# A change to a kernel

A Trainium2 kernel in Tile. Each change is traced through the code before it is run; then its result is given, and at the end why.

## The inputs

From the reference program:

~~~python
D_MODEL = 1024
BATCH = 1
SEQ = 256
DEPTH = 2
EPS = 1e-6
D_FF = 4 * D_MODEL
CONV_CH = D_MODEL // 2
CONV_WIDTH = 31
ATTN_HEAD_DIM = 64
ATTN_HEADS = (D_MODEL // 2) // ATTN_HEAD_DIM
ATTN_WIDTH = ATTN_HEADS * ATTN_HEAD_DIM
MOBA_BLOCK = 256
MOBA_TOP_K = 3
MOBA_Q_CHUNK = 32
AB_IN_WIDTH = 2 * CONV_CH + 3 * ATTN_WIDTH
AB_OUT_WIDTH = CONV_CH + ATTN_WIDTH
LRU_WIDTH = D_MODEL
LRU_HEADS = 8
LRU_BLOCK = LRU_WIDTH // LRU_HEADS
LRU_CONV_WIDTH = 4
LRU_C = 8.0
N_EVEN = (DEPTH + 1) // 2
N_ODD = DEPTH // 2
kernel_name = "hybrid_conformer_moba_rglru_block"
_drawn_inputs = setup_inputs
def setup_inputs(seed: int = 0) -> dict:
    key = jax.random.key(seed)
    ks = iter(jax.random.split(key, 32))
    f32 = jnp.float32
    def nrm(shape, fan_in):
        return jax.random.normal(next(ks), shape, f32) * (fan_in ** -0.5)
    def gain(shape):
        return 1.0 + 0.02 * jax.random.normal(next(ks), shape, f32)
    def bias(shape):
        return 0.01 * jax.random.normal(next(ks), shape, f32)
    x = jax.random.normal(next(ks), (BATCH, SEQ, D_MODEL), f32)
    a_c = jax.random.uniform(next(ks), (N_ODD, LRU_WIDTH), f32, 0.9, 0.999)
    a_base = a_c ** (1.0 / LRU_C)
    lam = jnp.log(a_base) - jnp.log1p(-a_base)
    return {
        "x": x,
        "mix_norm": gain((DEPTH, D_MODEL)),
        "mlp_norm": gain((DEPTH, D_MODEL)),
        "w_up": nrm((DEPTH, D_MODEL, D_FF), D_MODEL),
        "w_down": nrm((DEPTH, D_FF, D_MODEL), D_FF),
        "ab_w_in": nrm((N_EVEN, D_MODEL, AB_IN_WIDTH), D_MODEL),
        "ab_conv_w": nrm((N_EVEN, CONV_WIDTH, CONV_CH), CONV_WIDTH),
        "ab_ln_g": gain((N_EVEN, CONV_CH)),
        "ab_ln_b": bias((N_EVEN, CONV_CH)),
        "ab_w_out": nrm((N_EVEN, AB_OUT_WIDTH, D_MODEL), AB_OUT_WIDTH),
        "c_w_in": nrm((N_ODD, D_MODEL, 2 * LRU_WIDTH), D_MODEL),
        "c_conv_w": nrm((N_ODD, LRU_CONV_WIDTH, LRU_WIDTH), LRU_CONV_WIDTH),
        "c_conv_b": bias((N_ODD, LRU_WIDTH)),
        "c_w_r": nrm((N_ODD, LRU_HEADS, LRU_BLOCK, LRU_BLOCK), LRU_BLOCK),
        "c_b_r": bias((N_ODD, LRU_HEADS, LRU_BLOCK)),
        "c_w_i": nrm((N_ODD, LRU_HEADS, LRU_BLOCK, LRU_BLOCK), LRU_BLOCK),
        "c_b_i": bias((N_ODD, LRU_HEADS, LRU_BLOCK)),
        "c_lambda": lam,
        "c_w_out": nrm((N_ODD, LRU_WIDTH, D_MODEL), LRU_WIDTH),
        "final_norm": gain((D_MODEL,)),
    }
def setup_inputs(seed=0):
    import zlib
    import numpy as np
    out = dict(_drawn_inputs(seed))
    spreads = {}
    factors = {'mix_norm': 2.85,
     'ab_ln_g': 14.1,
     'ab_ln_b': 27.884,
     'c_conv_b': 23.405,
     'c_b_r': 64.0,
     'c_b_i': 81.824,
     'final_norm': 23.476,
     'mlp_norm': 5.207}
    for name, (base, spread) in spreads.items():
        noise = np.random.default_rng([zlib.crc32(name.encode()), seed]).standard_normal(out[name].shape)
        drawn = base * np.exp(spread * noise) if base else spread * noise
        out[name] = __import__('jax').numpy.asarray(drawn.astype(out[name].dtype))
    for name, factor in factors.items():
        out[name] = (out[name] * factor).astype(out[name].dtype)
    return out
~~~

## The kernel

This version passes the check below. Parts that the changes do not touch are left out, as marked.

~~~python
import concourse.bass as bass
import concourse.tile as tile
from concourse import mybir
from concourse._compat import with_exitstack
from concourse.masks import make_identity
F32 = mybir.dt.float32
F32R = mybir.dt.float32r
AF = mybir.ActivationFunctionType
OP = mybir.AluOpType
P = 128
S = 256
D = 1024
KD = D // P
NF = 4096 // P
CONVW = 31
EPS = 1e-6
BIG = 1e30
NRAW = 4
NSPL = 8
ARENA = 10496
WARM, XP, SIDE = 10, 4, (0, 0, 0, 0)
SETS = {AF.Sigmoid: "sigmoid", AF.Exp: "exp", AF.Tanh: "exp", AF.Sqrt: "sqrt", AF.Silu: "silu",
        AF.Gelu_apprx_tanh: "gelu"}
LAT = {"VV": 0.127, "AA": 0.143, "GG": 0.102, "VA": 0.128, "AV": 0.142, "VG": 0.155, "GV": 0.075, "AG": 0.17,
       "GA": 0.075, "TV": 0.196, "TA": 0.197, "VT": 0.26, "AT": 0.28, "GT": 0.26, "TT": 0.0}
FREE = 0.08
PAUSE, RISE = 1.0, 3.6
SWITCH, LOAD = 10.0, 1.3
LIFTS = {"weights": -2.0, "ln": 2.0}
ROUNDS = 10
DMA_START, DMA_DONE, DMA_RATE = 1.7, 1.0, 360e3
class Op:
    __slots__ = ("n", "engs", "calls", "cost", "preds", "succs", "raw", "func", "size", "rank", "left", "ready",
                 "start", "end", "eng", "lift")
class Plan:
    def __init__(self, nc):
        self.nc = nc
        self.ops = []
        self.seen = {}
        self.name = None
        self.engines = {"V": nc.vector, "A": nc.scalar, "G": nc.gpsimd, "T": nc.tensor, "S": nc.sync}
    @staticmethod
    def span(ap):
        if str(ap.space).endswith(bass.MemoryType.DRAM):
            return None
        psum = str(ap.space).endswith(bass.MemoryType.PSUM)
        dims = list(ap.ap)
        pitch, parts = dims[0]
        off = ap.offset
        p0 = off // pitch if pitch else 0
        lo = off % pitch if pitch else off
        hi = lo + sum(abs(s) * (n - 1) for s, n in dims[1:]) + 1
        return (ap.tensor.name, psum, p0, p0 + parts, lo, hi)
    def add(self, engs, calls, outs, ins, cost, func=None, size=0, after=()):
        o = Op()
        o.n, o.engs, o.calls, o.cost, o.func, o.size = len(self.ops), engs, calls, cost, func, size
        o.preds, o.raw, o.succs = set(), set(), []
        o.lift = LIFTS.get(self.name, 0.0) if engs != "T" else 0.0
        for aps, write in ((ins, False), (outs, True)):
            for ap in aps:
                sp = self.span(ap)
                if sp is None:
                    continue
                name, psum, p0, p1, lo, hi = sp
                rec = self.seen.setdefault(name, [])
                keep = []
                for a in rec:
                    q, qw, qe, a0, a1, b0, b1 = a
                    if psum:
                        hit = write or qw or qe != engs or len(engs) > 1
                        if hit and q != o.n:
                            o.preds.add(q)
                            if qw and not write:
                                o.raw.add(q)
                        if write and not qw and hit and p0 <= a0 and p1 >= a1:
                            continue
                        keep.append(a)
                        continue
                    over = a0 < p1 and p0 < a1 and b0 < hi and lo < b1
                    if over and (write or qw) and q != o.n:
                        o.preds.add(q)
                        if qw and not write:
                            o.raw.add(q)
                    if write and p0 <= a0 and p1 >= a1 and lo <= b0 and hi >= b1 and q != o.n:
                        continue
                    keep.append(a)
                if psum:
                    if engs == "T" and write:
                        keep = [a for a in keep if not (a[1] and a[2] == "T")]
                        keep.append((o.n, True, "T", 0, 128, 0, 512))
                    else:
                        keep = [a for a in keep if not (a[0] in o.preds and a[2] != "T")]
                        keep.append((o.n, write, engs, 0, 128, 0, 512))
                else:
                    keep.append((o.n, write, engs, p0, p1, lo, hi))
                self.seen[name] = keep
        for q in after:
            o.preds.add(q.n)
        o.preds.discard(o.n)
        self.ops.append(o)
        return o
    def schedule(self):
        for o in self.ops:
            for q in o.preds:
                self.ops[q].succs.append(o)
        nxt = None
        for o in reversed(self.ops):
            t = max((s.rank + self.lat(o, s) for s in o.succs), default=0.0)
            if o.engs == "T":
                t = max(t, nxt.rank if nxt else 0.0)
                nxt = o
            c = DMA_START + o.size / DMA_RATE if o.engs == "S" else min(o.cost.values())
            o.rank = t + c
        best = None
        for o in self.ops:
            o.rank += o.lift
        for _ in range(ROUNDS):
            end, order = self.forward()
            if best is None or end < best[0]:
                best = (end, [(o, o.eng, o.start) for o in order])
            self.backward()
            for o in self.ops:
                o.rank += o.lift
        self.order = best[1]
    @staticmethod
    def pick(c, now, key):
        return max((o for o in c if o.ready <= now + 1e-9), key=key)
    def switch(self, o, e):
        s = SETS.get(o.func) if e == "A" else None
        return s is not None and s != self.table and not (o.func == AF.Tanh and self.table)
    def begin(self, count):
        self.free = {e: 0.0 for e in "VAGTS"}
        self.cand = {e: [] for e in "VAGTS"}
        self.table = None
        for o in self.ops:
            o.ready, o.left = 0.0, count(o)
    def first(self, dmas):
        best = None
        for e in "TAVGS":
            c = self.cand[e]
            if e == "S":
                c = dmas[:1] if dmas and dmas[0].left == 0 else []
            if c:
                t = max(self.free[e], min(o.ready for o in c))
                if best is None or t < best[0]:
                    best = (t, e, c)
        return best
    def forward(self):
# ... lines 149 to 156 left out
        while len(order) < len(self.ops):
            now, e, c = self.first(dmas)
            o = self.pick(c, now, lambda o: (o.rank - SWITCH * self.switch(o, e), -o.n))
            if e == "G" and len(o.engs) > 1:
                wait = sum(q.cost["V"] for q in cand["V"] if q.engs == "V" and q.ready <= now and q.rank >= o.rank)
                if max(free["V"], now) + wait + o.cost["V"] < now + o.cost["G"]:
                    alone = [q for q in c if len(q.engs) == 1 and q.ready <= now + 1e-9]
                    if not alone:
# ... lines 165 to 194 left out
        return max(o.end for o in order), order
    def backward(self):
# ... lines 197 to 202 left out
        for _ in self.ops:
# ... lines 204 to 216 left out
            cand[e].remove(o)
            for q in o.preds:
                q = self.ops[q]
                q.ready = max(q.ready, o.rank + self.lat(q, o, q.eng, e))
                q.left -= 1
                if not q.left:
                    cand[q.eng].append(q)
    @staticmethod
    def lat(a, b, ea=None, eb=None):
        ea, eb = ea or a.engs[0], eb or b.engs
        if ea == "S":
            return DMA_DONE
        if a.n not in b.raw:
            return 0.0 if ea == eb else FREE
        return LAT.get(ea + eb[0], 0.2)
    def part(self, f):
        def g(*a, **k):
            was, self.name = self.name, f.__name__
            r = f(*a, **k)
            self.name = was
            return r
        return g
    def emit(self):
        self.schedule()
        done = []
        for o, eng, start in self.order:
            o.eng, o.start = eng, start
            r = []
            for method, a, k in o.calls:
                if callable(method):
                    r.append(method(self.engines[o.eng]))
                else:
                    r.append(getattr(self.engines[o.eng], method)(*a, **k))
            done.append((o, r))
        return done
def fsize(ap):
    n = 1
    for d in ap.shape[1:]:
        n *= d
    return n
def is_psum(ap):
    return str(ap.space).endswith(bass.MemoryType.PSUM)
@with_exitstack
def hybrid_trunk(ctx, tc, x, mix_norm, mlp_norm, w_up, w_down, ab_w_in, ab_conv_w, ab_ln_g, ab_ln_b,
                 ab_w_out, c_w_in, c_conv_w, c_conv_b, c_w_r, c_b_r, c_w_i, c_b_i, c_lambda,
                 c_w_out, final_norm, out):
    nc = tc.nc
    plan = Plan(nc)
    sb = ctx.enter_context(tc.tile_pool(name="sb", bufs=1))
    psum = ctx.enter_context(tc.tile_pool(name="psum", bufs=1, space=bass.MemoryType.PSUM))
    ctx.enter_context(tc.manual_schedule())
    def tl(name, shape=(P, S), dt=F32):
        return sb.tile(list(shape), dt, name=name)
    def isap(v):
        return hasattr(v, "ap") and hasattr(v, "tensor")
    def act(out, in_, func, scale=1.0, bias=None, accum=None):
        kw = {}
        ins = [in_]
        c = 0.05 if is_psum(in_) else 0.092
        c += fsize(in_) * 0.000833
        for n, v in (("scale", scale), ("bias", bias)):
            if isap(v):
                ins.append(v)
                c += 0.093
            if v is not None:
                kw[n] = v
        outs = [out]
        if accum is not None:
            kw["accum_out"] = accum
            outs.append(accum)
            c += 0.093
        return plan.add("A", [("activation", (out, in_, func), kw)], outs, ins, {"A": c}, func)
    def vcost(n, fast=False, ap=False):
        return 0.066 + n * (0.00052 if fast else 0.001042) + ((0.105 if fast else 0.062) if ap else 0.0)
    def tt(out, a, b, op, engs="V"):
        n = fsize(out)
        cost = {}
        if "V" in engs:
            cost["V"] = vcost(n)
        if "G" in engs:
            cost["G"] = 0.135 + n * 0.0021
        return plan.add(engs, [("tensor_tensor", (out, a, b), {"op": op})], [out], [a, b], cost)
    def stt(out, a, s, b, op0, op1):
        ins = [a, b] + ([s] if isap(s) else [])
        return plan.add("V", [("scalar_tensor_tensor", (out, a, s, b), {"op0": op0, "op1": op1})], [out], ins,
                        {"V": vcost(fsize(out), ap=isap(s))})
    def ts(out, a, s1, s2, op0, op1=None):
        ins = [a] + [s for s in (s1, s2) if isap(s)]
        kw = {"op0": op0}
        if op1 is not None:
            kw["op1"] = op1
        return plan.add("V", [("tensor_scalar", (out, a, s1, s2), kw)], [out], ins,
                        {"V": vcost(fsize(out), fast=not is_psum(a), ap=len(ins) > 1)})
    def copy(out, a):
        return plan.add("V", [("tensor_copy", (out, a), {})], [out], [a], {"V": vcost(fsize(out), not is_psum(a))})
    def move(out, a, scale=None):
        n, ap, far = fsize(out), scale is not None, not is_psum(a)
        def go(e):
            if e is nc.scalar:
                return e.activation(out, a, AF.Copy, **({"scale": scale} if ap else {}))
            return e.tensor_scalar(out, a, scale, None, op0=OP.mult) if ap else e.tensor_copy(out, a)
        return plan.add("VA", [(go, (), {})], [out], [a] + ([scale] if ap else []),
                        {"V": vcost(n, far, ap), "A": (0.092 if far else 0.05) + n * 0.000833 + 0.093 * ap}, AF.Copy)
    def ttr(out, a, b, scale, init, op0, op1, accum):
        return plan.add("V", [("tensor_tensor_reduce", (out, a, b, scale, init), {"op0": op0, "op1": op1, "accum_out": accum})],
                        [out, accum], [a, b], {"V": vcost(fsize(out)) + 0.01})
    def recip(out, a):
        return plan.add("V", [("reciprocal", (out, a), {})], [out], [a], {"V": 0.063 + fsize(out) * 0.00625})
    def scan(out, a, b):
        return plan.add("V", [("tensor_tensor_scan", (out, a, b, 0.0), {"op0": OP.mult, "op1": OP.add})], [out], [a, b],
                        {"V": 0.063 + fsize(out) * 0.00104})
    def memset(out, v, engs="G"):
        return plan.add(engs, [("memset", (out, v), {})], [out], [], {engs: 0.1 + fsize(out) * 0.0005})
    def mms(items, after=()):
        calls, outs, ins, c = [], [], [], 0.0
        for o, l, r, st, sp in items:
            calls.append(("matmul", (o,), {"lhsT": l, "rhs": r, "start": st, "stop": sp, "skip_group_check": True}))
            outs.append(o)
            ins += [l, r]
            c += max(fsize(r) / 2400.0, 0.0533) * (1 if l.dtype == F32R else 4) + 0.003
        return plan.add("T", calls, outs[:1], ins, {"T": c}, after=after)
    def transposes(items):
        calls = [("transpose", (o, i, d), {}) for o, i, d in items]
        return plan.add("T", calls, [items[0][0]], [i for _, i, _ in items] + [items[0][2]],
                        {"T": 0.109 * len(items)})
    def dma(out, in_, size):
        return plan.add("S", [("dma_start", (out, in_), {})], [out], [in_], {"S": 0.0}, size=size)
    ident = tl("ident", (P, P))
    identr = tl("identr", (P, P), F32R)
    ones = tl("ones", (P, P))
    pcol = tl("pcol", (P, P))
    wcol = tl("wcol", (P, P))
    eps_t = tl("eps", (P, 1))
    qs = tl("qs", (P, 4))
    tiny = tl("tiny", (P, 64))
    raws = [tl(f"raw{i}", (P, 2048)) for i in range(NRAW)]
    ri_raw = tl("ri_raw", (P, 2048))
    whs = [tl(f"wh{i}", (P, KD, P), F32R) for i in range(NSPL)]
    wls = [tl(f"wl{i}", (P, KD, P), F32R) for i in range(NSPL)]
    xT = [tl(f"xT{k}") for k in range(KD)]
    rstd, ssum, sumb = tl("rstd"), tl("ssum"), tl("sumb")
    arena = tl("arena", (P, ARENA))
    top = [0]
    def ar(*shape):
        n = 1
        for d in shape:
            n *= d
        assert top[0] + n <= ARENA, top[0] + n
        a = arena[:, top[0]:top[0] + n]
        top[0] += n
        if len(shape) == 2:
            a = a.rearrange("p (a b) -> p a b", a=shape[0])
        return a
    pools = {}
    def rot(tag, n=None, shape=(P, S), dt=F32):
        if tag not in pools:
            pools[tag] = [[tl(f"{tag}{i}", shape, dt) for i in range(n)], 0]
        p = pools[tag]
        t = p[0][p[1] % len(p[0])]
        p[1] += 1
        return t
    def arot(tag, n, size):
        if tag not in pools:
            pools[tag] = [[ar(size) for _ in range(n)], 0]
        return rot(tag)
    banks = {"a": [psum.tile([P, 512], F32, name=f"bank_a{i}") for i in range(4)],
             "b": [psum.tile([P, 512], F32, name=f"bank_b{i}") for i in range(4)]}
    bank_at = {"a": 0, "b": 0}
    def bank(tag):
        t = banks[tag][bank_at[tag] % len(banks[tag])]
        bank_at[tag] += 1
        return t
    pieces, units = [], []
    homes, split = [], []
    def piece(kind, ap, whole=True):
        homes.append(ri_raw if kind == "ri" else raws[sum(h is not ri_raw for h in homes) % NRAW])
        split.append(not whole)
        pieces.append((kind, ap))
        units.extend([(len(pieces) - 1, 0), (len(pieces) - 1, 1)])
        return [len(units) - 2, len(units) - 1]
    def cols(w, c, whole=True):
        return piece("c", w.rearrange("(k p) c -> p k c", p=P)[:, :, c * P:(c + 2) * P], whole)
    def rows(ap, whole=True):
        return piece("r", ap, whole)
    taken = [0, 0, 0]
    got = {}
    def load(n, lo=0, hi=KD):
        taken[1] = n + 1
        kind, ap = pieces[n]
        if kind == "ri":
            for j, w in enumerate((c_w_r, c_w_i)):
                dma(homes[n][:, j * 1024:(j + 1) * 1024].rearrange("p (k c) -> p k c", k=KD),
                    w[0].rearrange("h i j -> i h j"), P * 4096)
        else:
            dst = homes[n].rearrange("p (a b) -> p a b", a=ap.shape[1])
            if kind == "r":
                dma(dst, ap, P * 8192)
            else:
                dma(dst[:, lo:hi], ap[:, lo:hi], P * 8192 * (hi - lo) // KD)
    @plan.part
    def weights(u):
        while taken[0] <= u:
            v = taken[0]
            n, j = units[v]
            taken[0] += 1
            while taken[1] <= n:
                load(taken[1])
            if pieces[n][0] == "c":
                src = homes[n].rearrange("p (k c) -> p k c", k=KD)[:, :, j * P:(j + 1) * P]
            else:
                src = homes[n][:, j * 1024:(j + 1) * 1024].rearrange("p (k c) -> p k c", k=KD)
            if not split[n]:
                got[v] = src
                continue
            wh, wl = whs[taken[2] % NSPL], wls[taken[2] % NSPL]
            taken[2] += 1
            for h in range(2):
                q = slice(h * KD // 2, (h + 1) * KD // 2)
                move(wh[:, q], src[:, q])
                tt(wl[:, q], src[:, q], wh[:, q].bitcast(F32), OP.subtract, "VG")
            got[v] = (wh, wl)
        return got[u]
    w_in = ab_w_in[0]
    wv = w_in.rearrange("(k p) c -> p k c", p=P)[:, :, 2048:2560]
    u_gate, u_val, u_q, u_k = [], [], [], []
    for us in (((u_gate, 4), (u_val, 0)), ((u_q, 8), (u_k, 12))):
        for c in (0, 2):
            for u, at in us:
                u += cols(w_in, at + c)
    u_v = rows(wv[:, 0:4]) + rows(wv[:, 4:8])
    wo = ab_w_out[0].rearrange("(k p) c -> p k c", p=P)
    u_o = {}
    for k in (4, 6, 0, 2):
        u_o[k], u_o[k + 1] = rows(wo[:, k:k + 2])
    LAG, TAIL = 4, 4
    def mlp_units(layer):
        up, dn = [], []
        wd = w_down[layer].rearrange("(f p) c -> p f c", p=P)
        for f in range(0, NF + LAG, 2):
            if f < NF:
                up += cols(w_up[layer], f, False)
            if f >= LAG:
                dn += rows(wd[:, f - LAG:f - LAG + 2], False)
        return up, dn
# ... lines 461 to 482 left out
    R = lambda ap: ap.rearrange("a (b p) -> (a b) p", p=P)
# ... lines 484 to 488 left out
    def load_x(i):
        dma(xrow[i], xsrc[:, :, i * D // XP:(i + 1) * D // XP], 2 * P * 4096 // XP)
# ... lines 491 to 500 left out
    for _ in range(WARM):
        mms([(warm[:, :P], ones, ones, True, True)])
    memset(prow, 0.0)
    memset(wrow, 0.0)
    dma(wrow[:CONVW * 4], R(ab_conv_w[0]), 63488)
    col0 = {"mix": 0}
    r0 = 16
    for name, ap, n in (("mlp", R(mlp_norm), 16), ("lng", R(ab_ln_g), 4), ("lnb", R(ab_ln_b), 4),
                        ("cw", R(c_conv_w[0]), 32), ("cb", R(c_conv_b), 8), ("br", c_b_r[0], 8),
                        ("bi", c_b_i[0], 8), ("lam", R(c_lambda), 8)):
        dma(prow[r0:r0 + n], ap, n * 512)
        col0[name] = r0
        r0 += n
    def par(name, c):
        i = col0[name] + c
        return pcol[:, i:i + 1]
    def project(dst, u, xs):
        w = weights(u)
        for k in range(KD):
            mms([(dst, w[:, k, :], xs[k], k == 0, k == KD - 1)])
    def project_wide(b, u, xs):
        w = weights(u)
        for k in range(KD):
            mms([(b, w[0][:, k, :], xs[k][2], k == 0, False), (b[:, :S], w[1][:, k, :], xs[k][0], False, k == KD - 1)])
    def split_act(src, scale, tag, bufs, engs="VG"):
        t = rot(tag, bufs, (P, 2 * S), F32R)
        h, lo = t[:, :S], t[:, S:]
        if scale is None:
            move(h, src)
            tt(lo, src, h.bitcast(F32), OP.subtract, engs)
        else:
            move(h, src, scale)
            stt(lo, src, scale, h.bitcast(F32), OP.mult, OP.subtract)
        return h, lo, t
    def scaled(src, scale):
        t = rot("xg", KD)
        move(t, src, scale)
        return t
    def residual_chunk(k, acc, gname, g0, xs):
        tt(xT[k], acc, xT[k], OP.add)
        g = par(gname, g0 + k)
        xs[k] = scaled(xT[k], g) if gname == "mix" else split_act(xT[k], g, "x", KD)
        if k in (0, KD - 2):
            act(ssum if k == 0 else sumb, xT[k], AF.Square)
        else:
# ... lines 546 to 549 left out
            else:
                tt(sumb, sumb, sq, OP.add)
    def finish_norm():
        tt(ssum, ssum, sumb, OP.add, "VG")
        b = bank("b")
        mms([(b[:, :S], ones, ssum, True, True)])
        act(rstd, b[:, :S], AF.Sqrt, scale=1.0 / D, bias=eps_t)
        recip(rstd, rstd)
    xs = {}
    def x_chunk(k):
        b = bank("a")
        transposes([(b[:, t * P:(t + 1) * P], xrow[k * XP // KD][:, t, k % (KD // XP) * P:(k % (KD // XP) + 1) * P], ident) for t in range(2)])
        xs[k] = scaled(b[:, :S], par("mix", k))
        move(xT[k], b[:, :S])
    for k in range(KD):
        x_chunk(k)
    vgb = {c: (bank("b"), bank("b")) for c in range(2)}
    for k in range(KD):
        for c in range(2):
            for b, u in zip(vgb[c], (u_gate[c], u_val[c])):
                mms([(b[:, :S], weights(u)[:, k, :], xs[k], k == 0, k == KD - 1)])
    rcol = tiny[:, 0:2]
    for t in range(2):
        act(scr, xall[:, :, t], AF.Square, accum=rcol[:, t:t + 1])
    act(rcol, rcol, AF.Sqrt, scale=1.0 / D, bias=eps_t)
    recip(rcol, rcol)
    for t in range(2):
        ts(diag[:, t], ident, rcol[:, t:t + 1], None, OP.mult)
    memset(z[:, :, :CONVW - 1], 0.0)
    def gate_unit(c):
        vgb[c] = (bank("b"), bank("b"))
        project(vgb[c][0][:, :S], u_gate[c], xs)
    def gate_tail(c):
        gt = gts[c % 2]
        tt(gt, vgb[c][0][:, :S], rstd, OP.mult)
        act(gt, gt, AF.Sigmoid)
    def val_unit(c):
        project(vgb[c][1][:, :S], u_val[c], xs)
    def val_tail(c):
        tt(gts[c % 2], gts[c % 2], rstd, OP.mult, "VG")
        tt(z[:, c, CONVW - 1:], vgb[c][1][:, :S], gts[c % 2], OP.mult)
        aside = SIDE[c]
        for j in range(CONVW):
            src = z[:, c, j:j + S]
            w = wcol[:, j * 4 + c:j * 4 + c + 1]
            if j < aside:
                t = yside[c % 2] if j == 0 else prod[j % 3]
                act(t, src, AF.Copy, scale=w)
                if j:
                    tt(yside[c % 2], yside[c % 2], t, OP.add, "G")
            elif j == aside:
                ts(y[c], src, w, None, OP.mult)
            else:
                stt(y[c], src, w, y[c], OP.mult, OP.add)
        if aside:
            tt(y[c], y[c], yside[c % 2], OP.add, "VG")
    b = bank("a")
    for t in range(2):
        mms([(b[:, t * P:(t + 1) * P], ones, diag[:, t], t == 0, True)])
    transposes([(b[:, 256:384], wrow, ident)])
    transposes([(b[:, 384:512], prow, ident)])
    copy(rstd, b[:, :S])
    copy(wcol, b[:, 256:384])
    copy(pcol[:, 16:], b[:, 400:512])
    for c in range(2):
        gate_tail(c)
        val_tail(c)
    top[0] = base0
    dist = d = ar(S)
    def iota(e):
        e.iota(d[:, :P], pattern=[[-1, P]], base=P, channel_multiplier=1, allow_small_or_imprecise_dtypes=True)
        e.iota(d[:, P:], pattern=[[-1, P]], base=0, channel_multiplier=1, allow_small_or_imprecise_dtypes=True)
        return e.affine_select(d[:, P:], d[:, P:], pattern=[[-1, P]], compare_op=OP.is_ge, fill=BIG, base=0,
                               channel_multiplier=1)
    plan.add("G", [(iota, (), {})], [dist], [], {"G": 0.9})
    for h in range(8):
        c, r = divmod(h, 2)
        memset(qs[64 * r:64 * r + 64, c:c + 1], -0.125 * 2.0 ** (h + 1))
    vt = ar(2, 512)
    qT = [ar(S) for c in range(4)]
    kT = [ar(S) for c in range(4)]
    mean = ar(S)
    def qk_unit(u, dst, scale):
        b = bank("b")
        project(b[:, :S], u, xs)
        stt(dst, b[:, :S], scale, rstd, OP.mult, OP.mult)
    pT, oB, pr, mx, dens = {}, {}, {}, {}, {}
    def scores(h):
        c, r0 = divmod(h, 2)
        r = slice(64 * r0, 64 * r0 + 64)
        b = bank("b")
        mms([(b[:, :S], qT[c][r, P:], kT[c][r, :], True, True)])
# ... lines 642 to 653 left out
    def probs_t(h):
        b = bank("b")
        transposes([(b[:, P:S], pr[h][:, :P], ident), (b[:, S:384], pr[h][:, P:S], ident),
                    (b[:, :P], pr[h][:, S:384], ident)])
        t = arot("pT", 4, 384)
        move(t, b[:, :384])
        pT[h] = t
    def pv(h):
# ... lines 662 to 665 left out
        up, lo = (oB[c][:, u * P + 64 * r:u * P + 64 * r + 64] for u in range(2))
# ... lines 667 to 677 left out
        mx[4 + c] = arot("mo", 4, S)
        move(mx[4 + c], b[:, :S])
    for c in range(2, 4):
        gate_unit(c)
# ... lines 682 to 687 left out
        if c < 2:
            scores(c)
    for h in range(2):
        probs_t(h)
        scores(2 + h)
    probs_t(2)
    probs_t(3)
    bv2 = [bank("a"), bank("a")]
    for i in range(4):
        w = weights(u_v[i]).rearrange("p (a b) c -> p a (b c)", a=2)
        for a in range(2):
            k = 2 * i + a
            for t in range(2):
                mms([(bv2[t], xs[k][:, t * P:(t + 1) * P], w[:, a, :], k == 0, k == KD - 1)])
    for t in range(2):
        move(vt[:, t, :], bv2[t], rcol[:, t:t + 1])
    scores(4)
    pv(0)
    pv(1)
# ... lines 707 to 712 left out
    scores(7)
    @plan.part
    def ln():
        tt(mean, y[0], y[1], OP.add, "VG")
        tt(mean, mean, y[2], OP.add, "VG")
        b = bank("b")
        mms([(b[:, :S], ones, mean, True, False)])
# ... lines 720 to 722 left out
        for c in range(4):
            tt(y[c], y[c], mean, OP.subtract, "VG")
            act(sq[c], y[c], AF.Square)
            if c % 2:
                tt(sq[c - 1], sq[c - 1], sq[c], OP.add, "VG")
        b = bank("b")
        mms([(b[:, :S], ones, ssum, True, False)])
        mms([(b[:, :S], ones, sumb, False, True)])
        act(mean, b[:, :S], AF.Sqrt, scale=1.0 / 512, bias=eps_t)
        recip(mean, mean)
        for c in range(4):
            tt(y[c], y[c], mean, OP.mult, "VG")
            act(y[c], y[c], AF.Silu, scale=par("lng", c), bias=par("lnb", c))
            mx[c] = y[c]
    def accumulators():
        t = [bank("a") for _ in range(4)]
        return [t[c // 2][:, (c % 2) * S:(c % 2 + 1) * S] for c in range(KD)]
    def out_mm(acc, c, w, xp, start, stop):
        if not isinstance(w, tuple):
            return mms([(acc, w[:, c, :], xp, start, stop)])
        mms([(acc, a[:, c, :], b, start and n == 0, stop and n == 2)
             for n, (a, b) in enumerate(((w[0], xp[0]), (w[0], xp[1]), (w[1], xp[0])))])
    def out_rows(accs, u, xp, first):
        w = weights(u)
        for c in range(KD):
            out_mm(accs[c], c, w, xp, first and c % 2 == 0, False)
    def out_cols(accs, us, xps, done):
        ws = [weights(u) for u in us]
        for c0 in range(0, KD, 2):
            for c in (c0, c0 + 1):
                for i, (w, xp) in enumerate(zip(ws, xps)):
                    out_mm(accs[c], c, w, xp, False, i == len(us) - 1)
            done(c0)
            done(c0 + 1)
    def next_norm(accs, gname, g0, new):
        return lambda c: residual_chunk(c, accs[c], gname, g0, new)
    accs = accumulators()
    out_rows(accs, u_o[4], mx[4], True)
    pv(4)
    pv(5)
# ... lines 763 to 770 left out
    xs = {}
    out_cols(accs, [u_o[c] for c in range(4)], [mx[c] for c in range(4)], next_norm(accs, "mlp", 0, xs))
    def mlp(layer, xs, row_out):
        hid, held = {}, []
        for f in range(NF + LAG):
# ... lines 776 to 802 left out
    accs, us, hs = mlp(0, xs, None)
    xs = {}
# ... lines 805 to 812 left out
    act(e, e, AF.Exp, scale=-1.0)
# ... lines 814 to 828 left out
    for t in xps:
        memset(t[:, :3], 0.0)
    xc, gi, gr, ga, ym = {}, {}, {}, {}, {}
    def xr_proj(c):
        b = bank("b")
        project(b[:, :S], u_xr[c], xs)
        return b
    def xr_tail(c, b):
        xp = xps[c % 2]
        tt(xp[:, 3:], b[:, :S], rstd, OP.mult)
        t = ar(S)
        ts(t, xp[:, 0:S], par("cw", c), par("cb", c), OP.mult, OP.add)
        for j in range(1, 4):
            stt(t, xp[:, j:j + S], par("cw", j * KD + c), t, OP.mult, OP.add)
        xc[c] = t
    def gates(c):
        wri = (weights(u_r), weights(u_i))
        b = bank("b")
        r, i = arot("gr", 8, S), arot("gi", 8, S)
        for n, (w, dst, name) in enumerate(zip(wri, (r, i), ("br", "bi"))):
            mms([(b[:, n * S:(n + 1) * S], w[:, c, :], xc[c], n == 0, True)])
        for n, (dst, name) in enumerate(((r, "br"), (i, "bi"))):
            act(dst, b[:, n * S:(n + 1) * S], AF.Sigmoid, bias=par(name, c))
        gr[c], gi[c] = r, i
    def recur_a(c):
        a = arot("ga", 8, S)
        act(a, gr[c], AF.Exp, scale=neg8[:, c:c + 1])
        act(gr[c], gr[c], AF.Tanh, scale=pos8[:, c:c + 1])
        a2 = arot("a2", 2, S)
        tt(a2, a, a, OP.mult, "VG")
        stt(gr[c], a2, 1.0, gr[c], OP.add, OP.mult)
        tt(gi[c], gi[c], xc[c], OP.mult, "VG")
        ga[c] = a
    def recur_b(c):
        act(gr[c], gr[c], AF.Sqrt)
    def recur_c(c):
        tt(gi[c], gi[c], gr[c], OP.mult, "VG")
        scan(xc[c], ga[c], gi[c])
    def gate_chunk(c):
        b = bank("b")
        project(b[:, :S], u_gt[c], xs)
        g = arot("gg", 4, S)
        tt(g, b[:, :S], rstd, OP.mult)
        ym[c] = g
    def gate_out(c):
        act(ym[c], ym[c], AF.Gelu_apprx_tanh)
        tt(gi[c], ym[c], xc[c], OP.mult, "VG")
        mx[c] = gi[c]
# ... lines 877 to 916 left out
    xs = {}
# ... lines 918 to 921 left out
    dma(gfin, bass.AP(tensor=final_norm.tensor, offset=final_norm.offset, ap=[[0, P], [1, D]]), P * 4096)
    blocks = []
    def down_mm(block, w, hp, first, last):
        t, c0, c1, b = block
        s = slice(t * P, (t + 1) * P)
        wh, wl = (q.rearrange("p a b -> p (a b)")[:, c0:c1] for q in w)
        mms([(b[:, :c1 - c0], p[:, s], q, first and n == 0, last and n == 2)
             for n, (p, q) in enumerate(((hp[0], wh), (hp[1], wh), (hp[0], wl)))])
    xsp = {}
    def down_rows(u, hp, d):
# ... lines 932 to 937 left out
        if 4 <= d < 20:
# ... lines 939 to 941 left out
            for bt, c0, c1, b in blocks:
                if bt == t and c0 <= k * P < c1:
                    mms([(b[:, k * P - c0:(k + 1) * P - c0], q[:, t * P:(t + 1) * P], identr, False, False)
                         for q in xsp[k][:2]])
    _, us, hs = mlp(1, xs, down_rows)
    ws = [weights(u) for u in us]
    fcol = tiny[:, 40:56].rearrange("p (t n) -> p t n", t=2)
    o_dst = out[0].rearrange("(t p) d -> p t d", p=P)
    for n, block in enumerate(blocks):
        t, c0, c1, b = block
        xg, fc = xg2[t], fcol[:, t]
        for i in range(len(us)):
            down_mm(block, ws[i], hs[i], False, i == len(us) - 1)
        part = fc[:, n % 2 if n < 2 else n - 2:][:, :1]
        act(fsq[:, :c1 - c0], b[:, :c1 - c0], AF.Square, accum=part)
        tt(xg[:, c0:c1], b[:, :c1 - c0], gfin[:, c0:c1], OP.mult)
        if c1 < D:
            ts(fc[:, 4:5], part, 1.0 / D, EPS if c0 == 0 else fc[:, 4:5], OP.mult, OP.add)
            continue
        act(fc[:, 5:6], part, AF.Sqrt, scale=1.0 / D, bias=fc[:, 4:5])
        recip(fc[:, 6:7], fc[:, 5:6])
        for h in (slice(0, 512), slice(512, D)):
            move(xg[:, h], xg[:, h], fc[:, 6:7])
            dma(o_dst[:, t, h], xg[:, h], P * 2048)
    hybrid_trunk.plan = plan.emit()
_INS = ['x', 'mix_norm', 'mlp_norm', 'w_up', 'w_down', 'ab_w_in', 'ab_conv_w', 'ab_ln_g', 'ab_ln_b',
        'ab_w_out', 'c_w_in', 'c_conv_w', 'c_conv_b', 'c_w_r', 'c_b_r', 'c_w_i', 'c_b_i', 'c_lambda',
        'c_w_out', 'final_norm']
_OUTS = [((1, 256, 1024), 'float32')]
def kernel(**inputs):
    import numpy as _np
    import concourse.bacc as _bacc
    import concourse.tile as _tile
    from concourse import mybir as _mybir
    from concourse.bass_utils import run_bass_kernel_spmd as _run
    nc = _bacc.Bacc("TRN2", target_bir_lowering=False, num_devices=1)
    arrays, args = {}, []
    for name in _INS:
        a = _np.ascontiguousarray(inputs[name])
        arrays[f"in_{name}_dram"] = a
        args.append(nc.dram_tensor(f"in_{name}_dram", a.shape, _mybir.dt.from_np(a.dtype), kind="ExternalInput").ap())
    for i, (shape, dtype) in enumerate(_OUTS):
        dt = _mybir.dt.from_np(_np.dtype(dtype))
        args.append(nc.dram_tensor(f"out_{i}_dram", shape, dt, kind="ExternalOutput").ap())
    with _tile.TileContext(nc) as tc:
# ... lines 987 to 991 left out
~~~

## The check

Each version is built for the chip and then run in the instruction-level simulator with its race detector on. The run must end, and the outputs must be finite and agree with the reference within bounds. A version can fail by a data race, a semaphore race, a deadlock, NaN or inf, wrong values, a read of memory that it has not written, or a refusal by the build. The simulator fills memory that was never written with NaN and refuses most reads of bytes that still belong to an earlier tile. Tile gives a tile its slot at its first write; tiles of one tag take their slots in the order in which the code first writes them, while other ready work may be reordered; a deadlock over slots is found when the kernel is built.

## Change 1, to the kernel above

~~~diff
--- before.py
+++ after.py
@@ -15,7 +15,7 @@
 CONVW = 31
 EPS = 1e-6
 BIG = 1e30
-NRAW = 4
+NRAW = 5
 NSPL = 8
 ARENA = 10496
 WARM, XP, SIDE = 10, 4, (0, 0, 0, 0)
@@ -31,13 +31,14 @@
 DMA_START, DMA_DONE, DMA_RATE = 1.7, 1.0, 360e3
 class Op:
     __slots__ = ("n", "engs", "calls", "cost", "preds", "succs", "raw", "func", "size", "rank", "left", "ready",
-                 "start", "end", "eng", "lift")
+                 "start", "end", "eng", "lift", "forms")
 class Plan:
     def __init__(self, nc):
         self.nc = nc
         self.ops = []
         self.seen = {}
         self.name = None
+        self.shared, self.before = {}, {}
         self.engines = {"V": nc.vector, "A": nc.scalar, "G": nc.gpsimd, "T": nc.tensor, "S": nc.sync}
     @staticmethod
     def span(ap):
@@ -94,6 +95,12 @@
                 else:
                     keep.append((o.n, write, engs, p0, p1, lo, hi))
                 self.seen[name] = keep
+        o.forms = {}
+        for ap in [*outs, *ins]:
+            name = ap.tensor.name
+            if name in self.shared:
+                o.forms[name] = self.shared[name]
+                o.preds |= self.before.get(name, set())
         for q in after:
             o.preds.add(q.n)
         o.preds.discard(o.n)
@@ -236,17 +243,29 @@
             self.name = was
             return r
         return g
-    def emit(self):
+    def emit(self, renew):
         self.schedule()
         done = []
+        tiles, forms = {}, {name: 0 for name in self.shared}
+        def sub(v):
+            if not (hasattr(v, "ap") and hasattr(v, "tensor")) or v.tensor.name not in tiles:
+                return v
+            t = tiles[v.tensor.name]
+            new = bass.AP(tensor=t.tensor, offset=v.offset, ap=[list(d) for d in v.ap])
+            return new if new.dtype == v.dtype else new.bitcast(v.dtype)
         for o, eng, start in self.order:
             o.eng, o.start = eng, start
+            for name, form in o.forms.items():
+                if form != forms[name]:
+                    assert form == forms[name] + 1
+                    forms[name] = form
+                    tiles[name] = renew(name, form)
             r = []
             for method, a, k in o.calls:
                 if callable(method):
-                    r.append(method(self.engines[o.eng]))
+                    r.append(method(self.engines[o.eng], sub))
                 else:
-                    r.append(getattr(self.engines[o.eng], method)(*a, **k))
+                    r.append(getattr(self.engines[o.eng], method)(*map(sub, a), **{n: sub(v) for n, v in k.items()}))
             done.append((o, r))
         return done
 def fsize(ap):
@@ -311,10 +330,10 @@
         return plan.add("V", [("tensor_copy", (out, a), {})], [out], [a], {"V": vcost(fsize(out), not is_psum(a))})
     def move(out, a, scale=None):
         n, ap, far = fsize(out), scale is not None, not is_psum(a)
-        def go(e):
+        def go(e, sub):
             if e is nc.scalar:
-                return e.activation(out, a, AF.Copy, **({"scale": scale} if ap else {}))
-            return e.tensor_scalar(out, a, scale, None, op0=OP.mult) if ap else e.tensor_copy(out, a)
+                return e.activation(sub(out), sub(a), AF.Copy, **({"scale": scale} if ap else {}))
+            return e.tensor_scalar(sub(out), sub(a), scale, None, op0=OP.mult) if ap else e.tensor_copy(sub(out), sub(a))
         return plan.add("VA", [(go, (), {})], [out], [a] + ([scale] if ap else []),
                         {"V": vcost(n, far, ap), "A": (0.092 if far else 0.05) + n * 0.000833 + 0.093 * ap}, AF.Copy)
     def ttr(out, a, b, scale, init, op0, op1, accum):
@@ -350,9 +369,17 @@
     qs = tl("qs", (P, 4))
     tiny = tl("tiny", (P, 64))
     raws = [tl(f"raw{i}", (P, 2048)) for i in range(NRAW)]
-    ri_raw = tl("ri_raw", (P, 2048))
-    whs = [tl(f"wh{i}", (P, KD, P), F32R) for i in range(NSPL)]
-    wls = [tl(f"wl{i}", (P, KD, P), F32R) for i in range(NSPL)]
+    whs = [tl(f"wh{i}", (P, KD * P)) for i in range(NSPL)]
+    wls = [tl(f"wl{i}", (P, KD * P)) for i in range(NSPL)]
+    shared = {t.tensor.name: f"{n}{i}" for n, ts_ in (("wh", whs), ("wl", wls)) for i, t in enumerate(ts_)}
+    plan.shared = {n: 0 for n in shared}
+    def renew(name, form):
+        return sb.tile([P, KD * P], F32R if form % 2 else F32, name=f"{shared[name]}_{form}", tag=shared[name])
+    def take(t, part):
+        name = t.tensor.name
+        if plan.shared[name] % 2 != part:
+            plan.shared[name] += 1
+            plan.before[name] = {a[0] for a in plan.seen.get(name, [])}
     xT = [tl(f"xT{k}") for k in range(KD)]
     rstd, ssum, sumb = tl("rstd"), tl("ssum"), tl("sumb")
     arena = tl("arena", (P, ARENA))
@@ -387,32 +414,47 @@
         bank_at[tag] += 1
         return t
     pieces, units = [], []
-    homes, split = [], []
+    homes, pairs = [], {}
+    turn = {"raw": 0, "pair": 0, "whole": 0}
     def piece(kind, ap, whole=True):
-        homes.append(ri_raw if kind == "ri" else raws[sum(h is not ri_raw for h in homes) % NRAW])
-        split.append(not whole)
+        n = len(pieces)
         pieces.append((kind, ap))
-        units.extend([(len(pieces) - 1, 0), (len(pieces) - 1, 1)])
-        return [len(units) - 2, len(units) - 1]
+        us = [len(units), len(units) + 1]
+        units.extend([(n, 0), (n, 1)])
+        turn["whole"] = turn["whole"] + 1 if whole else 0
+        if turn["whole"] > NRAW:
+            i = turn["pair"] % NSPL
+            turn["pair"] += 1
+            homes.append((whs[i], wls[i]))
+        else:
+            raw = raws[turn["raw"] % NRAW]
+            turn["raw"] += 1
+            homes.append((raw[:, :1024], raw[:, 1024:]))
+        if not whole:
+            for u in us:
+                pairs[u] = turn["pair"] % NSPL
+                turn["pair"] += 1
+        return us
     def cols(w, c, whole=True):
         return piece("c", w.rearrange("(k p) c -> p k c", p=P)[:, :, c * P:(c + 2) * P], whole)
     def rows(ap, whole=True):
         return piece("r", ap, whole)
-    taken = [0, 0, 0]
+    taken = [0, 0]
     got = {}
     def load(n, lo=0, hi=KD):
         taken[1] = n + 1
         kind, ap = pieces[n]
-        if kind == "ri":
-            for j, w in enumerate((c_w_r, c_w_i)):
-                dma(homes[n][:, j * 1024:(j + 1) * 1024].rearrange("p (k c) -> p k c", k=KD),
-                    w[0].rearrange("h i j -> i h j"), P * 4096)
-        else:
-            dst = homes[n].rearrange("p (a b) -> p a b", a=ap.shape[1])
-            if kind == "r":
-                dma(dst, ap, P * 8192)
-            else:
-                dma(dst[:, lo:hi], ap[:, lo:hi], P * 8192 * (hi - lo) // KD)
+        for j, home in enumerate(homes[n]):
+            if home.tensor.name in shared:
+                take(home, 0)
+            if kind == "ri":
+                dma(home.rearrange("p (k c) -> p k c", k=KD), (c_w_r, c_w_i)[j][0].rearrange("h i j -> i h j"), P * 4096)
+                continue
+            h = ap.shape[1] // 2
+            a, b = (j * h, j * h + h) if kind == "r" else (max(lo, j * h), min(hi, j * h + h))
+            if a < b:
+                dst = home.rearrange("p (a b) -> p a b", a=h)
+                dma(dst[:, a - j * h:b - j * h], ap[:, a:b], P * 4096 * (b - a) // h)
     @plan.part
     def weights(u):
         while taken[0] <= u:
@@ -421,19 +463,25 @@
             taken[0] += 1
             while taken[1] <= n:
                 load(taken[1])
+            home = homes[n]
             if pieces[n][0] == "c":
-                src = homes[n].rearrange("p (k c) -> p k c", k=KD)[:, :, j * P:(j + 1) * P]
+                src = [home[k // 4].rearrange("p (k c) -> p k c", k=4)[:, k % 4, j * P:(j + 1) * P] for k in range(KD)]
+                half = [home[h].rearrange("p (k c) -> p k c", k=4)[:, :, j * P:(j + 1) * P] for h in range(2)]
             else:
-                src = homes[n][:, j * 1024:(j + 1) * 1024].rearrange("p (k c) -> p k c", k=KD)
-            if not split[n]:
+                t = home[j].rearrange("p (k c) -> p k c", k=KD)
+                src = [t[:, k] for k in range(KD)]
+                half = [t[:, :4], t[:, 4:]]
+            if v not in pairs:
                 got[v] = src
                 continue
-            wh, wl = whs[taken[2] % NSPL], wls[taken[2] % NSPL]
-            taken[2] += 1
+            wh, wl = (t[pairs[v]] for t in (whs, wls))
+            take(wh, 1)
+            take(wl, 1)
+            wh, wl = (t.rearrange("p (k c) -> p k c", k=KD).bitcast(F32R) for t in (wh, wl))
             for h in range(2):
-                q = slice(h * KD // 2, (h + 1) * KD // 2)
-                move(wh[:, q], src[:, q])
-                tt(wl[:, q], src[:, q], wh[:, q].bitcast(F32), OP.subtract, "VG")
+                q = slice(4 * h, 4 * h + 4)
+                move(wh[:, q], half[h])
+                tt(wl[:, q], half[h], wh[:, q].bitcast(F32), OP.subtract, "VG")
             got[v] = (wh, wl)
         return got[u]
     w_in = ab_w_in[0]
@@ -517,7 +565,7 @@
     def project(dst, u, xs):
         w = weights(u)
         for k in range(KD):
-            mms([(dst, w[:, k, :], xs[k], k == 0, k == KD - 1)])
+            mms([(dst, w[k], xs[k], k == 0, k == KD - 1)])
     def project_wide(b, u, xs):
         w = weights(u)
         for k in range(KD):
@@ -567,7 +615,7 @@
     for k in range(KD):
         for c in range(2):
             for b, u in zip(vgb[c], (u_gate[c], u_val[c])):
-                mms([(b[:, :S], weights(u)[:, k, :], xs[k], k == 0, k == KD - 1)])
+                mms([(b[:, :S], weights(u)[k], xs[k], k == 0, k == KD - 1)])
     rcol = tiny[:, 0:2]
     for t in range(2):
         act(scr, xall[:, :, t], AF.Square, accum=rcol[:, t:t + 1])
@@ -616,7 +664,7 @@
         val_tail(c)
     top[0] = base0
     dist = d = ar(S)
-    def iota(e):
+    def iota(e, sub):
         e.iota(d[:, :P], pattern=[[-1, P]], base=P, channel_multiplier=1, allow_small_or_imprecise_dtypes=True)
         e.iota(d[:, P:], pattern=[[-1, P]], base=0, channel_multiplier=1, allow_small_or_imprecise_dtypes=True)
         return e.affine_select(d[:, P:], d[:, P:], pattern=[[-1, P]], compare_op=OP.is_ge, fill=BIG, base=0,
@@ -694,7 +742,9 @@
     probs_t(3)
     bv2 = [bank("a"), bank("a")]
     for i in range(4):
-        w = weights(u_v[i]).rearrange("p (a b) c -> p a (b c)", a=2)
+        weights(u_v[i])
+        n, j = units[u_v[i]]
+        w = homes[n][j].rearrange("p (a b) -> p a b", a=2)
         for a in range(2):
             k = 2 * i + a
             for t in range(2):
@@ -739,7 +789,7 @@
         return [t[c // 2][:, (c % 2) * S:(c % 2 + 1) * S] for c in range(KD)]
     def out_mm(acc, c, w, xp, start, stop):
         if not isinstance(w, tuple):
-            return mms([(acc, w[:, c, :], xp, start, stop)])
+            return mms([(acc, w[c], xp, start, stop)])
         mms([(acc, a[:, c, :], b, start and n == 0, stop and n == 2)
              for n, (a, b) in enumerate(((w[0], xp[0]), (w[0], xp[1]), (w[1], xp[0])))])
     def out_rows(accs, u, xp, first):
@@ -846,7 +896,7 @@
         b = bank("b")
         r, i = arot("gr", 8, S), arot("gi", 8, S)
         for n, (w, dst, name) in enumerate(zip(wri, (r, i), ("br", "bi"))):
-            mms([(b[:, n * S:(n + 1) * S], w[:, c, :], xc[c], n == 0, True)])
+            mms([(b[:, n * S:(n + 1) * S], w[c], xc[c], n == 0, True)])
         for n, (dst, name) in enumerate(((r, "br"), (i, "bi"))):
             act(dst, b[:, n * S:(n + 1) * S], AF.Sigmoid, bias=par(name, c))
         gr[c], gi[c] = r, i
@@ -963,7 +1013,7 @@
         for h in (slice(0, 512), slice(512, D)):
             move(xg[:, h], xg[:, h], fc[:, 6:7])
             dma(o_dst[:, t, h], xg[:, h], P * 2048)
-    hybrid_trunk.plan = plan.emit()
+    hybrid_trunk.plan = plan.emit(renew)
 _INS = ['x', 'mix_norm', 'mlp_norm', 'w_up', 'w_down', 'ab_w_in', 'ab_conv_w', 'ab_ln_g', 'ab_ln_b',
         'ab_w_out', 'c_w_in', 'c_conv_w', 'c_conv_b', 'c_w_r', 'c_b_r', 'c_w_i', 'c_b_i', 'c_lambda',
         'c_w_out', 'final_norm']
~~~

### Trace

1. The hunks in order.
 - `NRAW` goes from 4 to 5.
 - `Op` gains `forms`, and `Plan` gains `shared` and `before`.
 - `add` records the current form of each shared tensor and adds `before` to `preds`.
 - `emit(renew)` makes a new tile at each change of form and maps operands through `sub`.
 - `move` and `iota` take `sub`.
 - `ri_raw` goes. `whs`/`wls` become F32 `(P, 1024)`, with `renew` giving tiles under tags `wh0`..`wl7`, and `take` advancing forms.
 - `piece`, `load` and `weights` assign homes as two halves and fix the pair index at definition.
 - The readers `project`, the first matmul loop, `u_v`, `out_mm` and `gates` index a list `w[k]` instead of a 3-D view.

2. Space. Before: 4 raws of 8192 bytes, `ri_raw` of 8192 and 16 tiles of 4096. After: 5 raws of 8192 and the same 16 tiles. The partition total is unchanged provided that `renew` reuses the slots. `tl` passes only `name=name`. All tiles from `tl` come from one call line in a pool with `bufs=1`, so their tags must follow the name, or the passing kernel would have one slot for everything. `tag=shared[name]` is then `"wh0"`, the old slot.

3. Homes in the first run of whole pieces. In definition order: gate 0, val 0, gate 2, val 2, q 0, k 0, q 2, k 2, v, v, then o 4, 6, 0, 2, which is 14 pieces. `turn["whole"]` is 1..5 for pieces 0..4, which go to raw 0..4. Pieces 5..12 go to pairs 0..7, and piece 13 (o 2/3) wraps to pair 0, the home of piece 5 (k 0/1). Is piece 5 still wanted? Its reader is `qk_unit`, which comes before `out_cols(accs, [u_o[c] ...])`. `take(home, 0)` sees form 0 and does nothing, so `add` finds the plain overlap of the new DMA with the old reads and orders it.

4. First split pieces (`mlp_units(0)`). `whole=False` resets the count, and raws rotate from raw 0. `turn["pair"]` is 9, so the units take pairs 1, 2, 3 and so on. There are 32 up and 32 down units, so the counter ends at 73. Two units of one call never share a pair, and the reuse distance is eight units, as `taken[2] % NSPL` gave. The tail is four units, pairs 5, 6, 7, 0, all distinct.

5. `ri` no longer has a dedicated buffer. `gates(c)` reads `weights(u_r), weights(u_i)` for c = 0..7 while `u_xr` and `u_gt` keep loading. Can a later load land on its home? The defining lines 461 to 482 are left out. The widths give 4 pieces for `u_xr`, 4 for `u_gt`, 1 for `ri` and 4 for `c_w_out`: 13 in all. `mx[c] = gi[c]` is a plain operand, so the output weights must be whole too. Five go to raws and eight to pairs, so 5 + 8 = 13 distinct homes. Whatever the order among them, none is overwritten before `mlp(1)` begins. That closes by the count.

6. Layer-1 whole pieces over the mlp(0) tail. They take pairs 1..7, 0 from counter 73. The tail weights in pairs 5, 6, 7, 0 are read by the step after `accs, us, hs = mlp(0, xs, None)`. Lines 805 to 812 are left out, but layer-1 projections need the `xs` built from that result, and five raw pieces and four pairs come before pair 5. The printed lines show no earlier load.

7. Index layout. For a "c" piece, `h` = 4 and half j holds k = 4j..4j+3 as (4, 256). The reader uses `home[k // 4]...[:, k % 4, j * P:(j + 1) * P]`: k = 0 gives half 0 row 0, k = 5 gives half 1 row 1, k = 7 gives half 1 row 3. For `wv`, `h` = 2 and half j holds rows 2j and 2j+1 of 512 columns. The reader's `"p (a b) -> p a b", a=2` with k = 2i + a matches. For `wo` and `w_down`, `h` = 1, so half j is one row block, and `t[:, k]` is output column block k. For "ri", half 0 is `c_w_r` and half 1 is `c_w_i`, matching units 0 and 1; `continue` comes before `ap.shape`. A partial `load(n, 0, 4)` gives (0, 4) for j = 0, and (4, 4), skipped, for j = 1.

8. Order between forms. At `take`, `before[name]` is all records in `seen`. Can a pruned record escape? A record is dropped only when a write covers it, and then `o.preds.add(q)` has already run, so it precedes transitively. Every new-form op gets `before`. A form's first op is a writer (a `move`, a subtract or a DMA), because readers depend on it through `seen`. Parity in `take` steps by one (0, 1, 2, 3), each followed at once by writes, so `assert form == forms[name] + 1` needs only that the schedule order respects `preds`. `forward` is partly left out. The candidate scheme with `left` (printed in `backward` and `first`) and the old kernel both need that order.

9. Does `sub` keep dtype and place? The renewed tile has 1024 elements per partition like the old, so `offset` and `ap` carry over. A weight view is F32R and the odd-form tile is F32R, so `new` is returned. `wh[:, q].bitcast(F32)` is rebuilt by `new.bitcast`. The matmul operands are therefore written as F32R by `move` and the subtract. Even forms are F32 and are read by F32 matmuls. `move` maps `out` and `a`; `scale` comes from `pcol` or `tiny`, never shared. Plan tracking relies on `bitcast` keeping `tensor.name`, and `split_act` already needs this for its read of `h.bitcast(F32)`.

10. Callables now receive `(engine, sub)`. `go` and `iota` were both changed. Whether the omitted set-up lines hold another one-argument callable is not visible.

11. Two engines writing halves of a renewed tile. `move(wh[:, q], ...)` for h = 0 may be on VectorE and for h = 1 on ScalarE. Both must wait for the earlier tile's last TensorE read. In the plan both carry `before`, but semaphores come from Tile: the earlier tile's release depends on all its accessors and the slot passes at first write. Automatic semaphores cover every write of a renewed tile, not only its first. The Trainium skill does not say how the second writer is ordered; nothing printed removes that wait.

12. Slot deadlock. Old-form ops all come earlier in the emitted order than the first new-form write, and DMAs stay in program order, so each wait points backward. `tc.manual_schedule()` keeps each engine in the emitted order, so a backward wait cannot close a cycle.

13. Weighing. No wrong home, index or dtype was found. The riskiest new access is the reuse of `wh`/`wl` slots by raw-weight DMAs and then by split halves on two engines. It is closed by `o.preds |= self.before.get(name, set())` together with the shared tag. `ri` is kept safe by 13 homes for 13 pieces. The remaining doubt lies in the builder's handling of renewed tiles and in the omitted lines. The forecast is a pass.

Verdict before the run: it passes the check (chance of passing: 80 in 100).

### Result

The version passed the check. It also gave the right result on a Trainium2 chip.

## Why change 1 passed

A near version deadlocked:

~~~text
DeadlockException: Deadlock detected!
Tile wh1_77 (needed by I-521, InstActivation from kernel.py::318) is waiting for a slot of tag 'wh1' (without tag= or offset=, a tile's tag is its name) of pool 'sb' (bufs=1); all of that tag's slots are held by nwh1_93.
If the tiles on a line above must be live at the same time, raise bufs= for their tag or give some of them another tag.
  line 1010, in kernel: with _tile.TileContext(nc) as tc:
~~~

From that version to this one (the hunks that bear on the fault; 5 others are left out):

~~~diff
--- before.py
+++ after.py
@@ -38,6 +38,6 @@
         self.ops = []
         self.seen = {}
-        self.alias = {}
         self.name = None
+        self.shared, self.before = {}, {}
         self.engines = {"V": nc.vector, "A": nc.scalar, "G": nc.gpsimd, "T": nc.tensor, "S": nc.sync}
     @staticmethod
@@ -97,4 +96,10 @@
                     keep.append((o.n, write, engs, p0, p1, lo, hi))
                 self.seen[name] = keep
+        o.forms = {}
+        for ap in [*outs, *ins]:
+            name = ap.tensor.name
+            if name in self.shared:
+                o.forms[name] = self.shared[name]
+                o.preds |= self.before.get(name, set())
         for q in after:
             o.preds.add(q.n)
@@ -239,15 +244,27 @@
             return r
         return g
-    def emit(self):
+    def emit(self, renew):
         self.schedule()
         done = []
+        tiles, forms = {}, {name: 0 for name in self.shared}
+        def sub(v):
+            if not (hasattr(v, "ap") and hasattr(v, "tensor")) or v.tensor.name not in tiles:
+                return v
+            t = tiles[v.tensor.name]
+            new = bass.AP(tensor=t.tensor, offset=v.offset, ap=[list(d) for d in v.ap])
+            return new if new.dtype == v.dtype else new.bitcast(v.dtype)
         for o, eng, start in self.order:
             o.eng, o.start = eng, start
+            for name, form in o.forms.items():
+                if form != forms[name]:
+                    assert form == forms[name] + 1
+                    forms[name] = form
+                    tiles[name] = renew(name, form)
             r = []
             for method, a, k in o.calls:
                 if callable(method):
-                    r.append(method(self.engines[o.eng]))
+                    r.append(method(self.engines[o.eng], sub))
                 else:
-                    r.append(getattr(self.engines[o.eng], method)(*a, **k))
+                    r.append(getattr(self.engines[o.eng], method)(*map(sub, a), **{n: sub(v) for n, v in k.items()}))
             done.append((o, r))
         return done
@@ -353,10 +370,15 @@
     tiny = tl("tiny", (P, 64))
     raws = [tl(f"raw{i}", (P, 2048)) for i in range(NRAW)]
-    whs = [sb.tile([P, KD, P], F32R, name=f"wh{i}", tag=f"wh{i}") for i in range(NSPL)]
-    wls = [sb.tile([P, KD, P], F32R, name=f"wl{i}", tag=f"wl{i}") for i in range(NSPL)]
-    nws = [[sb.tile([P, KD, P], F32, name=f"n{n}{i}", tag=f"{n}{i}") for i in range(NSPL)] for n in ("wh", "wl")]
-    for i in range(NSPL):
-        plan.alias[nws[0][i].tensor.name] = whs[i].tensor.name
-        plan.alias[nws[1][i].tensor.name] = wls[i].tensor.name
+    whs = [tl(f"wh{i}", (P, KD * P)) for i in range(NSPL)]
+    wls = [tl(f"wl{i}", (P, KD * P)) for i in range(NSPL)]
+    shared = {t.tensor.name: f"{n}{i}" for n, ts_ in (("wh", whs), ("wl", wls)) for i, t in enumerate(ts_)}
+    plan.shared = {n: 0 for n in shared}
+    def renew(name, form):
+        return sb.tile([P, KD * P], F32R if form % 2 else F32, name=f"{shared[name]}_{form}", tag=shared[name])
+    def take(t, part):
+        name = t.tensor.name
+        if plan.shared[name] % 2 != part:
+            plan.shared[name] += 1
+            plan.before[name] = {a[0] for a in plan.seen.get(name, [])}
     xT = [tl(f"xT{k}") for k in range(KD)]
     rstd, ssum, sumb = tl("rstd"), tl("ssum"), tl("sumb")
@@ -404,5 +426,5 @@
             i = turn["pair"] % NSPL
             turn["pair"] += 1
-            homes.append(tuple(t.rearrange("p a b -> p (a b)") for t in (nws[0][i], nws[1][i])))
+            homes.append((whs[i], wls[i]))
         else:
             raw = raws[turn["raw"] % NRAW]
@@ -424,7 +446,8 @@
         kind, ap = pieces[n]
         for j, home in enumerate(homes[n]):
-            typed = lambda q: q
+            if home.tensor.name in shared:
+                take(home, 0)
             if kind == "ri":
-                dma(home.rearrange("p (k c) -> p k c", k=KD), typed((c_w_r, c_w_i)[j][0].rearrange("h i j -> i h j")), P * 4096)
+                dma(home.rearrange("p (k c) -> p k c", k=KD), (c_w_r, c_w_i)[j][0].rearrange("h i j -> i h j"), P * 4096)
                 continue
             h = ap.shape[1] // 2
@@ -452,5 +475,8 @@
                 got[v] = src
                 continue
-            wh, wl = whs[pairs[v]], wls[pairs[v]]
+            wh, wl = (t[pairs[v]] for t in (whs, wls))
+            take(wh, 1)
+            take(wl, 1)
+            wh, wl = (t.rearrange("p (k c) -> p k c", k=KD).bitcast(F32R) for t in (wh, wl))
             for h in range(2):
                 q = slice(4 * h, 4 * h + 4)
@@ -988,5 +1014,5 @@
             move(xg[:, h], xg[:, h], fc[:, 6:7])
             dma(o_dst[:, t, h], xg[:, h], P * 2048)
-    hybrid_trunk.plan = plan.emit()
+    hybrid_trunk.plan = plan.emit(renew)
 _INS = ['x', 'mix_norm', 'mlp_norm', 'w_up', 'w_down', 'ab_w_in', 'ab_conv_w', 'ab_ln_g', 'ab_ln_b',
         'ab_w_out', 'c_w_in', 'c_conv_w', 'c_conv_b', 'c_w_r', 'c_b_r', 'c_w_i', 'c_b_i', 'c_lambda',
~~~

The weak point is one `bufs=1` slot serving raw F32 weights and split F32R weights in turn. Pair 1 goes through four forms: raw (a layer-0 piece), split in `mlp(0)`, raw again (layer 1), split in `mlp(1)`.

The near version declared just two tiles per tag, `whs[i]` and `nws[0][i]`, and reused each of them. `plan.alias` maps the name of one to the name of the other, presumably so that the planner orders their accesses (the lines that use it are not printed), but a tile gives up its slot only after all its accessors. `nwh1` is written again for layer 1, after the writes of `wh1` for `mlp(0)`, so it cannot release before `wh1` needs the slot. The message fits this: `wh1_77`, needed by I-521 (an activation, likely the ScalarE form of `move`), waits while `nwh1_93` holds tag `wh1`.

Here `take` advances the form, and `emit` calls `renew(name, form)` at the first op of each form after form 0, which is the tile first declared. Every form is thus its own tile with a finite life, and `sub` points the operands at it. `o.preds |= self.before.get(name, set())` puts every recorded access of the old form ahead of the new one, so the slot wait points backward only. The deciding rule, release after all accessors and slot at first write, is Tile's; the message, which names the waiting tile and the holder of the slot, agrees with it. The original kernel kept raw and split weights in separate tiles.

The trace in hindsight. The forecast was right. Step 12 decided it, resting on step 8: old-form ops all precede the first write of the new form, so the slot wait points backward. It did not say that a fresh tile per form is what makes this possible; two long-lived tiles under one tag would fail even with their accesses ordered in the planner.

One statement is false, without effect on the forecast: step 1 lists `u_v` among the readers that index a list `w[k]`, but its hunk takes `homes[n][j].rearrange("p (a b) -> p a b", a=2)` and still reads a 3-D view, as step 7 has it. The recounts agree: 14 first pieces, pair counter 9 then 73, tail pairs 5, 6, 7, 0.

Step 5's 13 pieces and step 6 rest partly on left-out lines. Step 8 and the DMA order in step 12 lean on the partly omitted `forward`, and step 11 ends on a guess about Tile. The pass settles the one-argument callable doubt of step 10, and the message's words that a tile's tag is its name without `tag=` settle the tag reuse of step 2.

To carry over. When buffers of two kinds alternate in one single-slot tag, check that every period of use is a new tile whose accessors all precede the next one's first write; ordering the accesses in the kernel's own planner does not shorten the life of a reused tile.
